# A change to a kernel

A Trainium2 kernel in Tile. Each change is traced through the code before it is run; then its result is given, and at the end why.

## The inputs

From the reference program:

~~~python
D_MODEL = 1024
BATCH = 1
SEQ = 256
DEPTH = 2
GRID_W = 64
CTX_LEN = 256
MLSTM_HEADS = 4
MLSTM_HEAD_DIM = D_MODEL // MLSTM_HEADS
D_MLSTM = MLSTM_HEADS * MLSTM_HEAD_DIM
MLSTM_CHUNK = 64
QK_CONV = 5
N_GATES = 2 * 2 * MLSTM_HEADS
FOURIER_GROUPS = 4
D_FOURIER = D_MODEL
FOURIER_GROUP_DIM = D_FOURIER // FOURIER_GROUPS
D_CONV = D_MODEL
DW_KERNEL = 31
D_FF = 2816
N_BRANCH = 3
D_BRANCH = D_MODEL
ALPHA = (2 * DEPTH) ** 0.25
BETA = (8 * DEPTH) ** -0.25
LN_EPS = 1e-5
IN_SIZES = (D_MLSTM, D_MLSTM, D_MLSTM, N_GATES, D_MLSTM, D_FOURIER, D_CONV, D_CONV, N_BRANCH * D_MODEL)
N_IN = sum(IN_SIZES)
N_QKVG = 3 * D_MLSTM + N_GATES
kernel_name = "hybrid_mlstm_fnet_conformer_prefix_dit"
_drawn_inputs = setup_inputs
def setup_inputs(seed: int = 0) -> dict:
    key = jax.random.key(seed)
    ks = jax.random.split(key, 24)
    nrm = lambda k, s: jax.random.normal(k, s, dtype=jnp.float32)
    i_bias = 0.1 * nrm(ks[10], (DEPTH, 2, 1, MLSTM_HEADS))
    f_bias = jnp.linspace(3.0, 6.0, MLSTM_HEADS, dtype=jnp.float32) + 0.1 * nrm(ks[11], (DEPTH, 2, 1, MLSTM_HEADS))
    return {
        "x": nrm(ks[0], (BATCH, SEQ, D_MODEL)),
        "c": nrm(ks[1], (BATCH, D_MODEL)),
        "ctx": nrm(ks[2], (BATCH, CTX_LEN, D_MODEL)),
        "c_ctx": nrm(ks[3], (D_MODEL,)),
        "w_ada": nrm(ks[4], (DEPTH, D_MODEL, 9 * D_MODEL)) * (0.5 * D_MODEL ** -0.5),
        "b_ada": 0.02 * nrm(ks[5], (DEPTH, 9 * D_MODEL)),
        "ln_g": 1.0 + 0.02 * nrm(ks[6], (DEPTH, 3, D_MODEL)),
        "ln_b": 0.02 * nrm(ks[7], (DEPTH, 3, D_MODEL)),
        "ffn_w1": nrm(ks[8], (DEPTH, 2, D_MODEL, D_FF)) * D_MODEL ** -0.5,
        "ffn_w3": nrm(ks[9], (DEPTH, 2, D_MODEL, D_FF)) * D_MODEL ** -0.5,
        "ffn_w2": nrm(ks[12], (DEPTH, 2, D_FF, D_MODEL)) * (D_FF ** -0.5 * BETA),
        "w_in": nrm(ks[13], (DEPTH, D_MODEL, N_IN)) * D_MODEL ** -0.5,
        "b_gates": jnp.concatenate([i_bias, f_bias], axis=2).reshape(DEPTH, N_GATES),
        "qk_conv_w": nrm(ks[14], (DEPTH, QK_CONV, 2 * D_MLSTM)) * QK_CONV ** -0.5,
        "mh_norm_g": 1.0 + 0.02 * nrm(ks[15], (DEPTH, D_MLSTM)),
        "dw_w": nrm(ks[16], (DEPTH, DW_KERNEL, D_CONV)) * DW_KERNEL ** -0.5,
        "dw_b": 0.02 * nrm(ks[17], (DEPTH, D_CONV)),
        "conv_norm_g": 1.0 + 0.02 * nrm(ks[18], (DEPTH, D_CONV)),
        "conv_norm_b": 0.02 * nrm(ks[19], (DEPTH, D_CONV)),
        "w_branch": nrm(ks[20], (DEPTH, N_BRANCH, D_BRANCH, D_MODEL)) * D_BRANCH ** -0.5,
        "w_out": nrm(ks[21], (DEPTH, D_MODEL, D_MODEL)) * (D_MODEL ** -0.5 * BETA),
    }
def setup_inputs(seed=0):
    import zlib
    import numpy as np
    out = dict(_drawn_inputs(seed))
    spreads = {}
    factors = {'ctx': 2.706,
     'c_ctx': 3.442,
     'b_ada': 5.534,
     'mh_norm_g': 49.999,
     'dw_b': 8.0,
     'conv_norm_g': 38.649,
     'conv_norm_b': 36.773}
    for name, (base, spread) in spreads.items():
        noise = np.random.default_rng([zlib.crc32(name.encode()), seed]).standard_normal(out[name].shape)
        drawn = base * np.exp(spread * noise) if base else spread * noise
        out[name] = jnp.asarray(drawn.astype(out[name].dtype))
    for name, factor in factors.items():
        out[name] = (out[name] * factor).astype(out[name].dtype)
    return out
~~~

## The kernel

This version passes the check below.

~~~python
import math
from contextlib import ExitStack
import numpy as np
import concourse.bass as bass
from concourse import mybir
F32 = mybir.dt.float32
F32R = mybir.dt.float32r
AF = mybir.ActivationFunctionType
ALU = mybir.AluOpType
PSUM = bass.MemoryType.PSUM
L = 2
P = 128
D = 1024
KT = 8
TX = 256
NH = 4
DH = 256
FF = 2816
FT = 22
GROUPS = [range(0, 6), range(6, 14), range(14, 22)]
QKC = 5
DWC = 31
ALPHA = (2 * L) ** 0.25
EPS = 1e-5
GRID_W = 64
C_ADA = 0
C_LNG = 72
C_LNB = 96
C_QK = 120
C_MH = 200
C_DW = 208
C_DWB = 456
C_CNG = 464
C_CNB = 472
C_BG = 480
NPC = 481
T_Q, T_K, T_O, T_F, T_CV, T_CG, T_MG = 0, 8, 16, 24, 32, 40, 48
NST = 72
XR = slice(0, TX)
CR = slice(TX, 2 * TX)
def hybrid_kernel(tc, x, ctx, pos, cc, wada, pcol, w1, w3, w2a, w2b, wst, wv, wg, wbr, wout, dfc, dft, idn, out):
    nc = tc.nc
    es = ExitStack()
    cst = es.enter_context(tc.tile_pool(name="cst", bufs=1))
    wp = es.enter_context(tc.tile_pool(name="wp", bufs=4))
    sp = es.enter_context(tc.tile_pool(name="sp", bufs=1))
    sm = es.enter_context(tc.tile_pool(name="sm", bufs=1))
    mmp = es.enter_context(tc.tile_pool(name="mmp", bufs=4, space=PSUM))
    atp = es.enter_context(tc.tile_pool(name="atp", bufs=4, space=PSUM))
    drp = es.enter_context(tc.tile_pool(name="drp", bufs=1, space=bass.MemoryType.DRAM))
    cnt = [0]
    def nm(s):
        cnt[0] += 1
        return f"{s}_{cnt[0]}"
    def slot(name, w=512, dt=F32):
        return sp.tile([P, 516], dt, tag="S", bufs=NS, name=nm(name))[:, :w]
    def aslot(name, w=512, dt=F32):
        return sp.tile([P, 516], dt, tag="A", bufs=NA, name=nm(name))[:, :w]
    def own(name, bufs, w=512, full=512):
        return sp.tile([P, full], F32, tag=name, bufs=bufs, name=nm(name))[:, :w]
    def small(name, w, bufs=1):
        return sm.tile([P, w], F32, tag=name, bufs=bufs, name=nm(name))
    def bank(pool, name):
        return pool.tile([P, 512], F32, tag="ps", name=nm(name))
    act = nc.scalar.activation
    V = nc.vector
    PE = nc.tensor
    ident = cst.tile([P, P], F32, name="ident")
    nc.sync.dma_start(out=ident, in_=idn)
    sc = cst.tile([P, KT, 32], F32, name="sc")
    cct = cst.tile([P, KT, 2], F32, name="cct")
    nc.sync.dma_start(out=cct, in_=cc)
    pc = cst.tile([P, L, NPC], F32, name="pc")
    onem = cst.tile([P, P], F32, name="onem")
    nc.gpsimd.memset(onem, 1.0 / D)
    ones = cst.tile([P, TX], F32, name="ones")
    nc.gpsimd.memset(ones, 1.0)
    mhalf = cst.tile([P, 8], F32, name="mhalf")
    nc.gpsimd.memset(mhalf, -0.5)
    nc.gpsimd.memset(sc, 0.0)
    act(sc[:, :, 0:2], cct, AF.Silu)
    RT = cst.tile([P, 512], F32, name="RT")
    RM = cst.tile([P, 512], F32, name="RM")
    RMh = cst.tile([P, 512], F32R, name="RMh")
    RMl = cst.tile([P, 512], F32R, name="RMl")
    identr = cst.tile([P, P], F32R, name="identr")
    V.tensor_copy(identr, ident)
    me = cst.tile([P, 2], F32, name="me")
    nc.gpsimd.memset(RT, 0.0)
    nc.gpsimd.memset(RM, 0.0)
    nc.gpsimd.memset(me, 0.0)
    ada = [cst.tile([P, 9, 2, KT], F32, name=f"ada{l}") for l in range(L)]
    mod = [cst.tile([P, 3, 2, 2, KT], F32, name=f"mod{l}") for l in range(L)]
    lng = cst.tile([P, L, 2, 24], F32, name="lng")
    qkw = cst.tile([P, L, 80], F32, name="qkw")
    dww = cst.tile([P, L, 256], F32, name="dww")
    mhg = cst.tile([P, L, KT], F32, name="mhg")
    def col(l, c):
        return pc[:, l, c:c + 1]
    def prep_params():
        for l in range(L):
            V.tensor_scalar(lng[:, l, 0, :], pc[:, l, C_LNG:C_LNG + 24], ALPHA, None, op0=ALU.mult)
            V.tensor_scalar(lng[:, l, 1, :], pc[:, l, C_LNB:C_LNB + 24], ALPHA, None, op0=ALU.mult)
            V.tensor_copy(qkw[:, l, 0:40], pc[:, l, C_QK:C_QK + 40])
            V.tensor_scalar(qkw[:, l, 40:80], pc[:, l, C_QK + 40:C_QK + 80], DH ** -0.5, None, op0=ALU.mult)
            V.tensor_scalar(dww[:, l, 0:248], pc[:, l, C_DW:C_DW + 248], 0.5, None, op0=ALU.mult)
            V.tensor_scalar(mhg[:, l, :], pc[:, l, C_MH:C_MH + 8], 0.5, None, op0=ALU.mult)
    queue = []
    busy = [False]
    def bg(n):
        if busy[0]:
            return
        busy[0] = True
        while n > 0 and queue:
            try:
                next(queue[0])
                n -= 1
            except StopIteration:
                queue.pop(0)
        busy[0] = False
    def flush():
        while queue:
            bg(1)
    rate = [0.0]
    debt = [0.0]
    def tick():
        debt[0] += rate[0]
        n = int(debt[0])
        debt[0] -= n
        bg(n)
    def wchunk(src, w=1024):
        tick()
        with tc.high_priority(offset=PRE):
            raw = wp.tile([P, 1024], F32, tag="raw", bufs=NR, name=nm("raw"))[:, :w]
            nc.sync.dma_start(out=raw, in_=src)
            hi = wp.tile([P, 1024], F32R, tag="hi", bufs=NW, name=nm("whi"))[:, :w]
            lo = wp.tile([P, 1024], F32R, tag="lo", bufs=NW, name=nm("wlo"))[:, :w]
            act(hi, raw, AF.Copy)
            V.tensor_tensor(lo, raw, hi.bitcast(F32), op=ALU.subtract)
        return hi, lo
    def split_into(h, l, src):
        act(h, src, AF.Copy)
        V.tensor_tensor(l, src, h.bitcast(F32), op=ALU.subtract)
    def mm3(ps, W, X, ks, cs, first=True, last=True):
        n = len(ks)
        for i, kt in enumerate(ks):
            wh = W[0][:, i * P:(i + 1) * P]
            wl = W[1][:, i * P:(i + 1) * P]
            xh, xl = X[kt][0][:, cs], X[kt][1][:, cs]
            PE.matmul(ps, wh, xh, start=first and i == 0, stop=False)
            PE.matmul(ps, wh, xl, start=False, stop=False)
            PE.matmul(ps, wl, xh, start=False, stop=last and i == n - 1)
    def proj(tiles, X, nk, T, halves):
        parts = [XR, CR] if halves and T == 512 else [slice(0, T)]
        for r in parts:
            for ps, W, *x_only in tiles:
                if r == XR or not any(x_only):
                    mm3(ps[:, r], W, X, range(nk), r)
    def streams(T):
        return [(0, XR)] if T == TX else [(0, XR), (1, CR)]
    def ada_job(l, v):
        ps = bank(atp, "adaps")
        for kt in range(KT):
            raw = wp.tile([P, 1024], F32, tag="raw", bufs=NR, name=nm("araw"))
            nc.sync.dma_start(out=raw, in_=wada[l, kt * P:(kt + 1) * P, v * D:(v + 1) * D])
            for j in range(4):
                PE.matmul(ps[32 * j:32 * j + 32, 0:256], sc[:, kt, :], raw[:, 256 * j:256 * j + 256],
                          start=kt == 0, stop=kt == KT - 1)
            yield
        rows = own("adar", 1, 256, 256)
        act(rows, ps[:, 0:256], AF.Copy)
        pt = bank(atp, "adat")
        for hf in range(2):
            PE.transpose(pt[:, hf * P:(hf + 1) * P], rows[:, hf * P:(hf + 1) * P], ident)
        view = pt[:, 0:256].rearrange("p (hf j q) -> p j hf q", hf=2, j=4)
        for s in range(2):
            V.tensor_tensor(ada[l][:, v, s, :].rearrange("p (j hf) -> p j hf", hf=2), view[:, :, :, s],
                            pc[:, l, C_ADA + 8 * v:C_ADA + 8 * v + 8].rearrange("p (j hf) -> p j hf", hf=2),
                            op=ALU.add)
        sub, kind = divmod(v, 3)
        if kind == 2 and sub != 1:
            V.tensor_scalar(ada[l][:, v, :, :], ada[l][:, v, :, :], 0.5, None, op0=ALU.mult)
        if kind == 1:
            for s in range(2):
                sh, scl = ada[l][:, v - 1, s, :], ada[l][:, v, s, :]
                A, B = mod[l][:, sub, 0, s, :], mod[l][:, sub, 1, s, :]
                pl, ps_ = (l, sub - 1) if sub else (l - 1, 2)
                g = pc[:, pl, C_LNG + 8 * ps_:C_LNG + 8 * ps_ + 8]
                b = pc[:, pl, C_LNB + 8 * ps_:C_LNB + 8 * ps_ + 8]
                V.scalar_tensor_tensor(A, scl, 1.0, g, op0=ALU.add, op1=ALU.mult)
                V.scalar_tensor_tensor(B, scl, 1.0, b, op0=ALU.add, op1=ALU.mult)
                V.tensor_tensor(B, B, sh, op=ALU.add)
        yield
    def modcol(l, sub, which, s, dt):
        return mod[l][:, sub, which, s, dt:dt + 1]
    def gatecol(l, sub, s, dt):
        return ada[l][:, 3 * sub + 2, s, dt:dt + 1]
    class Norm:
        def __init__(self):
            self.acc = {}
        def add(self, s, y):
            if s not in self.acc:
                a = self.acc[s] = own("acc", 2)
                act(a[:, 256:512], y, AF.Square)
                V.tensor_copy(a[:, 0:256], y)
                return
            a = self.acc[s]
            q = own("sq", 2, 256, 256)
            act(q, y, AF.Square)
            V.tensor_tensor(a[:, 0:256], a[:, 0:256], y, op=ALU.add)
            V.tensor_tensor(a[:, 256:512], a[:, 256:512], q, op=ALU.add)
        def stats(self, s):
            ps = bank(atp, "lnps")
            PE.matmul(ps, onem, self.acc[s], start=True, stop=True)
            tr = own("lnT", 1)
            V.transpose(tr, ps)
            v = tr.rearrange("p (b j) -> p b j", j=32)
            red = small("lnred", 16, 2)
            V.tensor_tensor(red[:, 0:8], v[:, 0:8, 0], v[:, 0:8, 0], op=ALU.mult)
            V.scalar_tensor_tensor(red[:, 8:16], v[:, 8:16, 0], EPS, red[:, 0:8], op0=ALU.add, op1=ALU.subtract)
            rr = small("lnrr", 16, 2)
            nc.gpsimd.tensor_tensor(rr[:, 0:8], red[:, 8:16], mhalf, op=ALU.pow)
            V.scalar_tensor_tensor(rr[:, 8:16], v[:, 0:8, 0], -1.0, rr[:, 0:8], op0=ALU.mult, op1=ALU.mult)
            bc = own("lnbc", 2)
            V.transpose(bc.rearrange("p (b j) -> p b j", j=32), rr.unsqueeze(2).to_broadcast([P, 16, 32]))
            return bc
    def norm_tile(bc, y):
        V.tensor_tensor(y, y, bc[:, 0:256], op=ALU.mult)
        V.tensor_tensor(y, y, bc[:, 256:512], op=ALU.add)
    def new_operand(T):
        return [(slot("opH", T, F32R), slot("opL", T, F32R)) for _ in range(KT)]
    def modulate(src, U, dt, l, sub, s, r):
        u = own("u", 3, 256, 256)
        act(u, src, AF.Identity, scale=modcol(l, sub, 0, s, dt), bias=modcol(l, sub, 1, s, dt))
        split_into(U[dt][0][:, r], U[dt][1][:, r], u)
    def ln_close(bc, s, r, ys, nxt, U):
        for dt in range(KT):
            y = ys[dt][:, r]
            norm_tile(bc, y)
            modulate(y, U, dt, nxt[0], nxt[1], s, r)
    later = []
    def rescale(ys, l, j, T):
        for dt in range(KT):
            y = ys[dt][:, 0:T]
            act(y, y, AF.Identity, scale=lng[:, l, 0, 8 * j + dt:8 * j + dt + 1],
                bias=lng[:, l, 1, 8 * j + dt:8 * j + dt + 1])
    def run_later():
        while later:
            later.pop(0)()
    def ln_output(N, ys, l, j):
        bc = N.stats(0)
        hs = []
        for dt in range(KT):
            y = ys[dt][:, XR]
            norm_tile(bc, y)
            act(y, y, AF.Identity, scale=col(l, C_LNG + 8 * j + dt), bias=col(l, C_LNB + 8 * j + dt))
            if dt % 4 == 3:
                for tt in range(2):
                    ps = bank(atp, "outps")
                    for i in range(4):
                        PE.transpose(ps[:, i * P:(i + 1) * P], ys[dt - 3 + i][:, tt * P:(tt + 1) * P], ident)
                    o = aslot("outs")
                    act(o, ps, AF.Copy)
                    nc.sync.dma_start(out=out[tt * P:(tt + 1) * P, (dt - 3) * P:(dt + 1) * P], in_=o)
    def residual(ps, ys, dt, l, sub, s, r, psr):
        V.scalar_tensor_tensor(ys[dt][:, r], ps[:, psr], gatecol(l, sub, s, dt), ys[dt][:, r],
                               op0=ALU.mult, op1=ALU.add)
    def closing(srcs, ys, l, sub, T, get_chunk, X, ks, nxt, post):
        N = Norm()
        tail = TAIL if T == 512 else 0
        U = None
        for dt in range(KT - tail):
            ps = bank(mmp, "clo")
            mm3(ps[:, 0:T], get_chunk(dt), X, ks, slice(0, T))
            for s, r in streams(T):
                residual(ps, ys, dt, l, sub, s, r, r)
                N.add(s, ys[dt][:, r])
        bcs = {}
        if tail:
            W = {dt: get_chunk(dt) for dt in range(KT - tail, KT)}
            for s, r in streams(T):
                for dt in range(KT - tail, KT):
                    ps = bank(mmp, "clo")
                    mm3(ps[:, 0:256], W[dt], X, ks, r)
                    residual(ps, ys, dt, l, sub, s, r, slice(0, 256))
                    N.add(s, ys[dt][:, r])
                bcs[s] = N.stats(s)
        if nxt is None:
            ln_output(N, ys, l, sub)
            return None
        U = new_operand(T)
        for s, r in streams(T):
            ln_close(bcs[s] if s in bcs else N.stats(s), s, r, ys, nxt, U)
        later.append(lambda: rescale(ys, l, sub, T))
        return U
    def ffn(l, i, X, ys, T, nxt):
        sub = 2 * i
        G = {}
        def gated(fts, halves=False):
            tiles = []
            for ft in fts:
                for n, w in enumerate((w1, w3)):
                    W = ready[ft][n] if ft in ready else wchunk(w[l, i, ft])
                    tiles.append((bank(mmp, "ffps"), W))
                ready.pop(ft, None)
            proj(tiles, X, KT, T, halves)
            for n, ft in enumerate(fts):
                p1, p3 = tiles[2 * n][0], tiles[2 * n + 1][0]
                sg = aslot("sg", T)
                act(sg, p1[:, 0:T], AF.Silu)
                V.tensor_tensor(sg, p3[:, 0:T], sg, op=ALU.mult)
                G[ft] = (aslot("gh", T, F32R), slot("gl", T, F32R))
                split_into(G[ft][0], G[ft][1], sg)
        gated([0, 1], True)
        run_later()
        for ft in range(2, 7):
            gated([ft])
        for gi, grp in enumerate(GROUPS):
            def chunk(dt):
                if gi == 0:
                    return wchunk(w2a[l, i, dt], 768)
                return wchunk(w2b[l, i, gi - 1, dt])
            if gi == 2:
                U = closing(None, ys, l, sub, T, chunk, G, list(grp), nxt, None)
                break
            for dt in range(KT):
                ps = bank(mmp, "w2ps")
                mm3(ps[:, 0:T], chunk(dt), G, list(grp), slice(0, T))
                for s, r in streams(T):
                    residual(ps, ys, dt, l, sub, s, r, r)
            for ft in grp:
                del G[ft]
            for ft in range(grp[-1] + 2, min(grp[-1] + 10, FT)):
                gated([ft])
        return U
    def conv_taps(dst, src, wcols, n, T):
        dv = dst.rearrange("p (s t) -> p s t", t=TX)
        sv = src.rearrange("p (s t) -> p s t", t=TX)
        for j in range(n):
            o = j - n // 2
            if o == 0:
                continue
            a, b = max(0, -o), TX - max(0, o)
            V.scalar_tensor_tensor(dv[:, :, a:b], sv[:, :, a + o:b + o], wcols[:, j:j + 1], dv[:, :, a:b],
                                   op0=ALU.mult, op1=ALU.add)
            yield
    def mixer(l, X, ys, nxt):
        TQ = 512 if l == 0 else TX
        last = l == L - 1
        hs = drp.tile([KT, P, TQ], F32, name=f"hs{l}")
        cs = drp.tile([KT, P, TQ], F32, name=f"cs{l}")
        pg = bank(mmp, "gps")
        first = [(pg, wchunk(wg[l]))]
        early = {}
        for t in (T_K, T_K + 1, T_Q):
            early[t] = bank(mmp, "qk")
            first.append((early[t], wchunk(wst[l, t]), t == T_Q and last))
        proj(first, X, KT, 512, True)
        run_later()
        for dt in range(KT):
            nc.sync.dma_start(out=hs[dt], in_=ys[dt][:, 0:TQ])
        gs = aslot("gs")
        act(gs, pg, AF.Identity, bias=col(l, C_BG))
        lf = aslot("lf")
        mn = aslot("mn")
        act(lf, gs, AF.Abs)
        act(lf, lf, AF.Exp, scale=-1.0)
        act(lf, lf, AF.Ln, bias=ones[:, 0:1])
        V.tensor_scalar(mn, gs, 0.0, None, op0=ALU.min)
        V.tensor_tensor(lf, mn, lf, op=ALU.subtract)
        RF = aslot("RF")
        for s, r in ((1, CR), (0, XR)):
            for d in range(2):
                q = 64 * d
                def rev(ap):
                    return ap[:, ::-1] if d else ap
                V.tensor_tensor_scan(rev(RF[q:q + 4, r]), ones[q + 32:q + 36, :], rev(lf[q + 32:q + 36, r]), 0.0,
                                     op0=ALU.mult, op1=ALU.add)
                V.tensor_tensor(RT[q:q + 4, r], gs[q:q + 4, r], RF[q:q + 4, r], op=ALU.subtract)
                V.tensor_tensor_scan(rev(RM[q:q + 4, r]), rev(RT[q:q + 4, r]), rev(RT[q:q + 4, r]),
                                     0.0 if s else me[q:q + 4, 0:1], op0=ALU.max, op1=ALU.max)
                V.tensor_tensor(RT[q + 32:q + 36, r], RF[q:q + 4, r], RM[q:q + 4, r], op=ALU.add)
                if s:
                    e = r.start if d else r.stop - 1
                    V.tensor_tensor(me[q:q + 4, 0:1], RF[q:q + 4, e:e + 1], RM[q:q + 4, e:e + 1], op=ALU.add)
                    V.tensor_copy(me[q:q + 4, 1:2], RF[q:q + 4, e:e + 1])
        pt = bank(atp, "gt")
        for tt in range(4):
            PE.transpose(pt[:, tt * P:(tt + 1) * P], RT[:, tt * P:(tt + 1) * P], ident)
        pv = pt.rearrange("p (t d q) -> p t d q", t=4, d=2)
        acol = small("acol", 32).rearrange("p (t d h) -> p t d h", t=4, d=2)
        enm = small("enm", 32).rearrange("p (t d h) -> p t d h", t=4, d=2)
        V.tensor_copy(acol, pv[:, :, :, 0:4])
        act(enm, pv[:, :, :, 32:36], AF.Exp, scale=-1.0)
        split_into(RMh, RMl, RM)
        E = small("E", 8)
        idv = ident.rearrange("p (d q) -> p d q", d=2)[:, :, 0:4]
        V.tensor_scalar(E.rearrange("p (d h) -> p d h", d=2), idv, me[:, 1:2], None, op0=ALU.mult)
        pe = bank(atp, "pe")
        PE.matmul(pe[:, 0:8], ones[:, 0:P], E, start=True, stop=True)
        fend = small("fend", 8)
        V.tensor_copy(fend, pe[:, 0:8])
        actx = small("actx", 16).rearrange("p (t d h) -> p t d h", t=2, d=2)
        for t in range(2):
            V.tensor_tensor(actx[:, t], acol[:, 2 + t], fend.rearrange("p (d h) -> p d h", d=2), op=ALU.add)
        NC = Norm()
        def conv_job(dt):
            pcv = bank(mmp, "cv")
            proj([(pcv, wchunk(wst[l, T_CV + dt]))], X, KT, TQ, False)
            yield
            pcg = bank(mmp, "cg")
            proj([(pcg, wchunk(wst[l, T_CG + dt]))], X, KT, TQ, False)
            yield
            z = own("cz", 1, TQ)
            act(z, pcg[:, 0:TQ], AF.Tanh, scale=0.5)
            V.scalar_tensor_tensor(z, z, 1.0, pcv[:, 0:TQ], op0=ALU.add, op1=ALU.mult)
            y = own("cy", 1, TQ)
            wc = dww[:, l, 31 * dt:31 * dt + 31]
            act(y, z, AF.Identity, scale=wc[:, 15:16], bias=col(l, C_DWB + dt))
            for n, _ in enumerate(conv_taps(y, z, wc, DWC, TQ)):
                if n % 2:
                    yield
            for s, r in streams(TQ):
                NC.add(s, y[:, r])
            nc.sync.dma_start(out=cs[dt], in_=y)
            yield
        for dt in range(KT):
            queue.append(conv_job(dt))
        rate[0] = 136.0 / 60
        Ha = [slot("ha", TQ) for _ in range(KT)]
        Vt = {}
        def qk_tile(t, tile, T):
            if t + tile in early:
                ps = early.pop(t + tile)
            else:
                ps = bank(mmp, "qk")
                proj([(ps, wchunk(wst[l, t + tile]))], X, KT, T, False)
            o = slot("qk", T)
            w = qkw[:, l, 5 * (t + tile):5 * (t + tile) + 5]
            act(o, ps[:, 0:T], AF.Identity, scale=w[:, 2:3])
            for _ in conv_taps(o, ps[:, 0:T], w, QKC, T):
                pass
            return o
        def v_pair(hp):
            Ws = [wchunk(wv[l, hp, c]) for c in range(4)]
            for t0 in (0, 2):
                pss = [bank(mmp, "v") for _ in range(2)]
                for kt in range(KT):
                    wh, wl = (w[:, (kt % 2) * 512:(kt % 2) * 512 + 512] for w in Ws[kt // 2])
                    for ps, tt in zip(pss, (t0, t0 + 1)):
                        xh, xl = (a[:, tt * P:(tt + 1) * P] for a in X[kt])
                        PE.matmul(ps, xh, wh, start=kt == 0, stop=False)
                        PE.matmul(ps, xh, wl, start=False, stop=False)
                        PE.matmul(ps, xl, wh, start=False, stop=kt == KT - 1)
                for ps, tt in zip(pss, (t0, t0 + 1)):
                    v = slot("v", 516)
                    vv = v.rearrange("p (h e) -> p h e", h=2)
                    act(vv[:, :, 0:256], ps.rearrange("p (h e) -> p h e", h=2), AF.Copy)
                    V.tensor_scalar(vv[:, :, 256:258], vv[:, :, 0:2], 1.0, 1.0, op0=ALU.min, op1=ALU.max)
                    Vt[2 * hp, tt] = v[:, 0:257]
                    Vt[2 * hp + 1, tt] = v[:, 258:515]
        def attend(h, s, qT, kT, so):
            c0 = TX * s
            def scores(k0):
                ps = bank(atp, "pS")
                for st in range(2):
                    for kt in range(2):
                        PE.matmul(ps[:, st * 256:(st + 1) * 256], kT[kt][:, k0 + st * P:k0 + (st + 1) * P],
                                  qT[kt][:, c0:c0 + 256], start=kt == 0, stop=kt == 1)
                return ps
            pS = scores(c0)
            pC = scores(TX) if s == 0 else None
            lay = [[(0, 0, 256), (256, 128, 128)], [(0, 0, 128), (128, 0, 256)]]
            Pm, Pc = [], []
            for d in range(2):
                pb = bank(atp, "pb")
                pick = identr[:, 64 * d + h:64 * d + h + 1].to_broadcast([P, P])
                PE.matmul(pb[:, 0:256], pick, RMh[:, c0:c0 + 256], start=True, stop=False)
                PE.matmul(pb[:, 0:256], pick, RMl[:, c0:c0 + 256], start=False, stop=True)
                if s == 0:
                    w = aslot("pc")
                    for st in range(2):
                        act(w[:, st * 256:(st + 1) * 256], pb[:, 0:256], AF.Exp, scale=-1.0,
                            bias=actx[:, st, d, h:h + 1])
                    V.tensor_tensor(w, pC, w, op=ALU.mult)
                    Pc.append(w)
                pm = aslot("pm", 384)
                for st, (c, t, n) in enumerate(lay[d]):
                    act(pm[:, c:c + n], pb[:, t:t + n], AF.Exp, scale=-1.0, bias=acol[:, 2 * s + st, d, h:h + 1])
                    dc = c + (st * P - t)
                    sgn = -1 if d else 1
                    nc.gpsimd.affine_select(pm[:, dc:dc + P], pm[:, dc:dc + P], pattern=[[sgn, P]],
                                            compare_op=ALU.is_ge, fill=0.0, base=0, channel_multiplier=-sgn)
                    V.tensor_tensor(pm[:, c:c + n], pS[:, st * 256 + t:st * 256 + t + n], pm[:, c:c + n], op=ALU.mult)
                Pm.append(pm)
            hh = aslot("hh")
            for tt in range(2):
                ho = hh[:, tt * 256:(tt + 1) * 256]
                rc = small("rc", 2, 4)
                for d in range(2):
                    pn = bank(atp, "pn")
                    terms = []
                    for st, (c, t, n) in enumerate(lay[d]):
                        if t <= tt * P < t + n:
                            cc_ = c + tt * P - t
                            terms.append((Pm[d][:, cc_:cc_ + P], Vt[h, 2 * s + st]))
                    if s == 0:
                        for st in range(2):
                            terms.append((Pc[d][:, st * 256 + tt * P:st * 256 + (tt + 1) * P], Vt[h, 2 + st]))
                    for n, (a, b) in enumerate(terms):
                        PE.matmul(pn[:, 0:257], a, b, start=n == 0, stop=n == len(terms) - 1)
                    act(rc[:, d:d + 1], pn[:, 256:257], AF.Abs)
                    V.tensor_scalar(rc[:, d:d + 1], rc[:, d:d + 1], enm[:, 2 * s + tt, d, h:h + 1], None, op0=ALU.max)
                    V.reciprocal(rc[:, d:d + 1], rc[:, d:d + 1])
                    if d == 0:
                        act(ho, pn[:, 0:256], AF.Copy, scale=rc[:, 0:1])
                    else:
                        V.scalar_tensor_tensor(ho, pn[:, 0:256], rc[:, 1:2], ho, op0=ALU.mult, op1=ALU.add)
                st6 = small("st6", 6, 4)
                mv = small("mv", 2, 4)
                V.bn_stats(st6, ho)
                V.bn_aggr(mv, st6)
                rs = small("rs", 2, 4)
                V.tensor_scalar(rs[:, 0:1], mv[:, 1:2], EPS, None, op0=ALU.add)
                nc.gpsimd.tensor_tensor(rs[:, 1:2], rs[:, 0:1], mhalf[:, 0:1], op=ALU.pow)
                V.tensor_scalar(ho, ho, mv[:, 0:1], rs[:, 1:2], op0=ALU.subtract, op1=ALU.mult)
            pT = bank(atp, "pT")
            for vt in range(2):
                for tt in range(2):
                    PE.transpose(pT[:, vt * 256 + tt * P:vt * 256 + tt * P + P],
                                 hh[:, tt * 256 + vt * P:tt * 256 + vt * P + P], ident)
            for vt in range(2):
                V.tensor_tensor(Ha[2 * h + vt][:, c0:c0 + 256], pT[:, vt * 256:(vt + 1) * 256],
                                so[vt][:, c0:c0 + 256], op=ALU.mult)
        for h in range(NH):
            kT = [qk_tile(T_K, 2 * h + i, 512) for i in range(2)]
            if h % 2 == 0:
                v_pair(h // 2)
            qT = [qk_tile(T_Q, 2 * h + i, TQ) for i in range(2)]
            so = []
            for i in range(2):
                dt = 2 * h + i
                ps = bank(mmp, "o")
                proj([(ps, wchunk(wst[l, T_O + dt]))], X, KT, TQ, False)
                o = slot("so", TQ)
                act(o, ps[:, 0:TQ], AF.Tanh, scale=0.5)
                act(o, o, AF.Identity, scale=mhg[:, l, dt:dt + 1], bias=mhg[:, l, dt:dt + 1])
                so.append(o)
            for s, r in reversed(streams(TQ)):
                attend(h, s, qT, kT, so)
        merged = [None] * KT
        def branch(b, H):
            for dt in range(KT):
                pm_ = bank(mmp, "mg")
                proj([(pm_, wchunk(wst[l, T_MG + 8 * b + dt]))], X, KT, TQ, False)
                th = aslot("th", TQ)
                act(th, pm_[:, 0:TQ], AF.Tanh, scale=0.5)
                pb_ = bank(mmp, "br")
                proj([(pb_, wchunk(wbr[l, b, dt]))], H, KT, TQ, False)
                if b == 0:
                    merged[dt] = slot("mrg", TQ)
                    V.scalar_tensor_tensor(merged[dt], th, 1.0, pb_[:, 0:TQ], op0=ALU.add, op1=ALU.mult)
                else:
                    V.scalar_tensor_tensor(th, th, 1.0, pb_[:, 0:TQ], op0=ALU.add, op1=ALU.mult)
                    V.tensor_tensor(merged[dt], merged[dt], th, op=ALU.add)
        def operand_of(src):
            U = []
            for dt in range(KT):
                U.append((slot("opH", TQ, F32R), slot("opL", TQ, F32R)))
                split_into(U[dt][0], U[dt][1], src[dt])
            return U
        branch(0, operand_of(Ha))
        del Ha
        def table(src, w):
            raw = aslot("tabr", w)
            nc.sync.dma_start(out=raw, in_=src)
            t = (aslot("tabh", w, F32R), aslot("tabl", w, F32R))
            split_into(t[0], t[1], raw)
            return t
        chan = table(dfc, 512)
        time = [table(dft[:, k, :], 516) for k in range(2)]
        cosr = aslot("cosr")
        nc.sync.dma_start(out=cosr.rearrange("p (k t) -> p k t", k=2), in_=dft[:, :, 0:TX])
        mid = aslot("mid")
        nc.gpsimd.memset(mid, 0.0)
        Hb = [None] * KT
        for g in range(4):
            fT = []
            for i in range(2):
                ps = bank(mmp, "f")
                proj([(ps, wchunk(wst[l, T_F + 2 * g + i]))], X, KT, TQ, False)
                f = (aslot("fh", TQ, F32R), aslot("fl", TQ, F32R))
                split_into(f[0], f[1], ps[:, 0:TQ])
                fT.append(f)
            Hb[g] = (slot("opH", TQ, F32R), slot("opL", TQ, F32R))
            Hb[4 + g] = (slot("opH", TQ, F32R), slot("opL", TQ, F32R))
            for s, r in streams(TQ):
                pq = []
                ps = bank(atp, "pq")
                for tt in range(2):
                    o = ps[:, tt * 256:(tt + 1) * 256]
                    for ct in range(2):
                        fh, fl = (a[:, s * TX + tt * P:s * TX + (tt + 1) * P] for a in fT[ct])
                        ch, cl = (a[:, ct * 256:(ct + 1) * 256] for a in chan)
                        PE.matmul(o, fh, ch, start=ct == 0, stop=False)
                        PE.matmul(o, fh, cl, start=False, stop=False)
                        PE.matmul(o, fl, ch, start=False, stop=ct == 1)
                for tt in range(2):
                    o = ps[:, tt * 256:(tt + 1) * 256]
                    t = aslot("pq", 512, F32R)
                    hi, lo = t[:, 0:256], t[:, 256:512]
                    V.tensor_copy(mid[:, (2 * s + tt) * P + 32 * g:(2 * s + tt) * P + 32 * g + 1], o[:, P:P + 1])
                    act(hi[:, 0:P], o[:, 0:P], AF.Copy)
                    act(hi[:, P:256], o[:, P:256], AF.Copy, scale=-1.0)
                    V.tensor_tensor(lo[:, 0:P], o[:, 0:P], hi[:, 0:P].bitcast(F32), op=ALU.subtract)
                    V.scalar_tensor_tensor(lo[:, P:256], o[:, P:256], -1.0, hi[:, P:256].bitcast(F32),
                                           op0=ALU.mult, op1=ALU.subtract)
                    z = t.bitcast(F32).rearrange("p (a b) -> p a b", a=2)[:, :, P:P + 1]
                    nc.gpsimd.memset(z, 0.0)
                    pq.append((hi, lo))
                ps = bank(atp, "hb")[:, 0:TX + 2]
                n = 0
                for tt in range(2):
                    for part in range(2):
                        ph, pl = (a[:, part * P:(part + 1) * P] for a in pq[tt])
                        ch, cl = (a[:, part * 258:(part + 1) * 258] for a in time[tt])
                        PE.matmul(ps, ph, ch, start=n == 0, stop=False)
                        PE.matmul(ps, ph, cl, start=False, stop=False)
                        PE.matmul(ps, pl, ch, start=False, stop=n == 3)
                        n += 1
                fwd, bwd = ps[:, 0:TX], ps[:, 1:TX + 1][:, ::-1]
                split_into(Hb[g][0][:, r], Hb[g][1][:, r], fwd)
                split_into(Hb[4 + g][0][:, r], Hb[4 + g][1][:, r], bwd)
        ps = bank(atp, "mid")
        for s, r in streams(TQ):
            for tt in range(2):
                PE.matmul(ps[:, r], mid[:, (2 * s + tt) * P:(2 * s + tt + 1) * P], cosr[:, tt * 256:(tt + 1) * 256],
                          start=tt == 0, stop=tt == 1)
        rows = (aslot("midh", TQ, F32R), aslot("midl", TQ, F32R))
        split_into(rows[0], rows[1], ps[:, 0:TQ])
        for g in range(4):
            for part in range(2):
                nc.sync.dma_start(out=Hb[4 + g][part][0:1, :].bitcast(F32),
                                  in_=rows[part][32 * g:32 * g + 1, :].bitcast(F32))
        branch(1, Hb)
        del Hb
        flush()
        rate[0] = 0.0
        bcs = [NC.stats(s) for s, r in streams(TQ)]
        Hc = []
        for dt in range(KT):
            y = aslot("cn", TQ)
            nc.sync.dma_start(out=y, in_=cs[dt])
            for s, r in streams(TQ):
                norm_tile(bcs[s], y[:, r])
            act(y, y, AF.Silu, scale=col(l, C_CNG + dt), bias=col(l, C_CNB + dt))
            hc = (slot("opH", TQ, F32R), slot("opL", TQ, F32R))
            split_into(hc[0], hc[1], y)
            Hc.append(hc)
        branch(2, Hc)
        del Hc
        M = []
        ys = []
        for dt in range(KT):
            m = (slot("opH", TQ, F32R), slot("opL", TQ, F32R))
            act(m[0], merged[dt], AF.Copy, scale=0.5)
            V.scalar_tensor_tensor(m[1], merged[dt], 0.5, m[0].bitcast(F32), op0=ALU.mult, op1=ALU.subtract)
            M.append(m)
            merged[dt] = None
            y = slot("y", TQ)
            nc.sync.dma_start(out=y, in_=hs[dt])
            ys.append(y)
        U = closing(None, ys, l, 1, TQ, lambda dt: wchunk(wout[l, dt]), M, range(KT), nxt, None)
        return U, ys
    U = new_operand(512)
    ys = [slot("y") for _ in range(KT)]
    ready = {}
    for half in range(2):
        ps = bank(atp, "adaps")
        for kt in range(KT):
            raw = wp.tile([P, 1024], F32, tag="raw", bufs=NR, name=nm("araw"))
            nc.sync.dma_start(out=raw.rearrange("p (v c) -> p v c", v=2),
                              in_=wada[0, kt * P:(kt + 1) * P, 0:2 * D].rearrange("k (v c) -> k v c", v=2)
                              [:, :, 512 * half:512 * half + 512])
            for j in range(4):
                PE.matmul(ps[32 * j:32 * j + 32, 0:256], sc[:, kt, :], raw[:, 256 * j:256 * j + 256],
                          start=kt == 0, stop=kt == KT - 1)
        if half == 0:
            nc.sync.dma_start(out=pc, in_=pcol)
        k4 = slice(4 * half, 4 * half + 4)
        dts = range(4 * half, 4 * half + 4)
        for dt in dts:
            nc.sync.dma_start(out=ys[dt][:, XR], in_=x[:, dt, :])
            nc.sync.dma_start(out=ys[dt][:, CR], in_=ctx[:, dt, :])
            p = own("sq", 2, 256, 256)
            nc.sync.dma_start(out=p, in_=pos[:, dt, :])
            V.tensor_tensor(ys[dt][:, XR], ys[dt][:, XR], p, op=ALU.add)
        rows = own("adar", 1, 256, 256)
        act(rows, ps[:, 0:256], AF.Copy)
        pt = bank(atp, "adat")
        for hf in range(2):
            PE.transpose(pt[:, hf * P:(hf + 1) * P], rows[:, hf * P:(hf + 1) * P], ident)
        view = pt[:, 0:256].rearrange("p (hf v j q) -> p v j hf q", hf=2, v=2, j=2)
        for v in range(2):
            bias = pc[:, 0, C_ADA + 8 * v + 4 * half:C_ADA + 8 * v + 4 * half + 4]
            for s in range(2):
                V.tensor_tensor(ada[0][:, v, s, k4].rearrange("p (j hf) -> p j hf", hf=2), view[:, v, :, :, s],
                                bias.rearrange("p (j hf) -> p j hf", hf=2), op=ALU.add)
        for s in range(2):
            V.tensor_scalar(mod[0][:, 0, 0, s, k4], ada[0][:, 1, s, k4], 1.0, None, op0=ALU.add)
            V.tensor_copy(mod[0][:, 0, 1, s, k4], ada[0][:, 0, s, k4])
        for dt in dts:
            for s, r in streams(512):
                modulate(ys[dt][:, r], U, dt, 0, 0, s, r)
        ready[half] = [wchunk(w[0, 0, half]) for w in (w1, w3)]
    for dt in range(KT):
        act(ys[dt], ys[dt], AF.Copy, scale=ALPHA)
    prep_params()
    queue.extend(ada_job(0, v) for v in range(2, 9))
    rate[0] = 1.0
    U = ffn(0, 0, U, ys, 512, (0, 1))
    flush()
    rate[0] = 0.0
    U, ys = mixer(0, U, ys, (0, 2))
    queue.extend(ada_job(1, v) for v in range(9))
    rate[0] = 1.25
    U = ffn(0, 1, U, ys, 512, (1, 0))
    flush()
    U = ffn(1, 0, U, ys, 512, (1, 1))
    U, ys = mixer(1, U, ys, (1, 2))
    ffn(1, 1, U, ys, TX, None)
    es.close()
NS = 41
NA = 13
NR = 4
NW = 5
PRE = 200
HP = 300
TAIL = 4
def _tiles(w, cols):
    *lead, K, M = w.shape
    n = len(lead)
    a = w.reshape(*lead, K // P, P, M // cols, cols)
    a = a.transpose(*range(n), n + 2, n + 1, n, n + 3)
    return np.ascontiguousarray(a).reshape(*lead, M // cols, P, K // P * cols)
def _cols(a):
    *lead, K = a.shape
    a = a.reshape(*lead, K // P, P)
    return np.moveaxis(a, -1, 0)
def _sincos(rows, cols, d):
    quarter = d // 4
    f = np.float32
    omega = f(1.0) / (f(10000.0) ** (np.arange(quarter, dtype=f) / f(quarter)))
    r = np.arange(rows, dtype=f)[:, None] * omega
    c = np.arange(cols, dtype=f)[:, None] * omega
    re = np.concatenate([np.sin(r), np.cos(r)], axis=-1)
    ce = np.concatenate([np.sin(c), np.cos(c)], axis=-1)
    emb = np.concatenate([np.broadcast_to(re[:, None, :], (rows, cols, d // 2)),
                          np.broadcast_to(ce[None, :, :], (rows, cols, d // 2))], axis=-1)
    return emb.reshape(rows * cols, d).astype(f)
def _feature_major(a):
    return np.ascontiguousarray(a.T.reshape(KT, P, -1).transpose(1, 0, 2))
def layout(i):
    i = {k: np.asarray(v) for k, v in i.items()}
    a = {}
    a["x"] = _feature_major(i["x"][0])
    a["ctx"] = _feature_major(i["ctx"][0])
    a["pos"] = _feature_major(_sincos(TX // GRID_W, GRID_W, D))
    a["cc"] = np.ascontiguousarray(np.stack([_cols(i["c"][0]), _cols(i["c_ctx"])], axis=-1))
    a["wada"] = np.ascontiguousarray(i["w_ada"])
    pc = np.zeros((P, L, NPC), np.float32)
    pc[:, :, C_ADA:C_ADA + 72] = _cols(i["b_ada"])
    pc[:, :, C_LNG:C_LNG + 24] = _cols(i["ln_g"]).reshape(P, L, 24)
    pc[:, :, C_LNB:C_LNB + 24] = _cols(i["ln_b"]).reshape(P, L, 24)
    pc[:, :, C_QK:C_QK + 80] = _cols(i["qk_conv_w"]).transpose(0, 1, 3, 2).reshape(P, L, 80)
    pc[:, :, C_MH:C_MH + 8] = _cols(i["mh_norm_g"])
    pc[:, :, C_DW:C_DW + 248] = _cols(i["dw_w"]).transpose(0, 1, 3, 2).reshape(P, L, 248)
    pc[:, :, C_DWB:C_DWB + 8] = _cols(i["dw_b"])
    pc[:, :, C_CNG:C_CNG + 8] = _cols(i["conv_norm_g"])
    pc[:, :, C_CNB:C_CNB + 8] = _cols(i["conv_norm_b"])
    g = np.zeros((L, D, P), np.float32)
    for n in range(4):
        pc[32 * n:32 * n + 4, :, C_BG] = i["b_gates"][:, 4 * n:4 * n + 4].T
        g[:, :, 32 * n:32 * n + 4] = i["w_in"][:, :, 3 * D + 4 * n:3 * D + 4 * n + 4]
    a["pcol"] = pc
    a["w1"] = _tiles(i["ffn_w1"], P)
    a["w3"] = _tiles(i["ffn_w3"], P)
    w2 = i["ffn_w2"]
    a["w2a"] = _tiles(w2[:, :, 0:6 * P], P)
    a["w2b"] = np.ascontiguousarray(_tiles(w2[:, :, 6 * P:].reshape(L, 2, 2, 8 * P, D), P))
    w_in = i["w_in"]
    o = 3 * D + 16
    keep = [w_in[:, :, 0:2 * D], w_in[:, :, o:]]
    a["wst"] = np.concatenate([_tiles(w, P) for w in keep], axis=1)
    v = w_in[:, :, 2 * D:3 * D].reshape(L, 4, 2, P, 2, 512)
    a["wv"] = np.ascontiguousarray(v.transpose(0, 4, 1, 3, 2, 5)).reshape(L, 2, 4, P, 1024)
    a["wg"] = _tiles(g, P)[:, 0]
    k = np.arange(P)
    own = np.concatenate([256 * q + k for q in range(4)] + [256 * q + np.where(k, 256 - k, P) for q in range(4)])
    wb = np.array(i["w_branch"])
    wb[:, 1] = wb[:, 1, own]
    a["wbr"] = _tiles(wb, P)
    a["wout"] = _tiles(i["w_out"], P)
    n = np.arange(TX)
    ang = 2 * math.pi * ((n[:, None] * n[None, :]) % TX) / TX
    cos, sin = (f(ang).astype(np.float32) / np.float32(16) for f in (np.cos, np.sin))
    a["dfc"] = np.concatenate([cos[:, 0:P + 1], sin[:, 1:P]], axis=1).reshape(2, P, 256).transpose(1, 0, 2).reshape(P, 512)
    tab = np.concatenate([cos, cos[:, 0:2], sin, sin[:, 0:2]], axis=1)
    a["dft"] = tab.reshape(2, P, 516).transpose(1, 0, 2)
    a["idn"] = np.eye(P, dtype=np.float32)
    return {k: np.ascontiguousarray(v) for k, v in a.items()}
NAMES = ["x", "ctx", "pos", "cc", "wada", "pcol", "w1", "w3", "w2a", "w2b", "wst", "wv", "wg", "wbr", "wout", "dfc",
         "dft", "idn"]
def kernel(**inputs):
    import concourse.bacc as bacc
    from concourse.bass_utils import run_bass_kernel_spmd
    from concourse.tile import TileContext
    arrays = {f"in_{k}_dram": v for k, v in layout(inputs).items()}
    nc = bacc.Bacc("TRN2", target_bir_lowering=False, num_devices=1)
    aps = []
    for k in NAMES:
        v = arrays[f"in_{k}_dram"]
        aps.append(nc.dram_tensor(f"in_{k}_dram", v.shape, mybir.dt.from_np(v.dtype), kind="ExternalInput").ap())
    o = nc.dram_tensor("out_0_dram", (TX, D), F32, kind="ExternalOutput").ap()
    with TileContext(nc) as tc:
        hybrid_kernel(tc, *aps, o)
    r = run_bass_kernel_spmd(nc, [arrays], core_ids=[0])
    return r.results[0]["out_0_dram"].reshape(1, TX, D)
~~~

## The check

Each version is built for the chip and then run in the instruction-level simulator with its race detector on. The run must end, and the outputs must be finite and agree with the reference within bounds. A version can fail by a data race, a semaphore race, a deadlock, NaN or inf, wrong values, a read of memory that it has not written, or a refusal by the build. The simulator fills memory that was never written with NaN and refuses most reads of bytes that still belong to an earlier tile. Tile gives a tile its slot at its first write; tiles of one tag take their slots in the order in which the code first writes them, while other ready work may be reordered; a deadlock over slots is found when the kernel is built. The race detector takes semaphore waits and drains, with what follows from them, as order. Queue order serves between TensorE's matmuls and transposes, except in the row-tile case below; on another engine it does not order a compute instruction's write after an earlier compute instruction's read, whatever the distance. It also counts as data races, when nothing orders them, two engines on one PSUM bank and 32-partition quadrant, reads included; two matmuls from different row tiles of one tiling mode into one bank and quadrant; and two Pool instructions in which different Q7 cores both read or both write the same 16 partitions, the cores being counted from each operand's start partition. A wait on an engine's compute instruction covers its earlier compute instructions. Most reads of SBUF or PSUM bytes last written under another tensor's name are refused, padding included.

## Change 1, to the kernel above

~~~diff
--- before.py
+++ after.py
@@ -71,6 +71,7 @@
     cct = cst.tile([P, KT, 2], F32, name="cct")
     nc.sync.dma_start(out=cct, in_=cc)
     pc = cst.tile([P, L, NPC], F32, name="pc")
+    pw = aslot("pw", 272).rearrange("p (k c) -> p k c", k=4)
     onem = cst.tile([P, P], F32, name="onem")
     nc.gpsimd.memset(onem, 1.0 / D)
     ones = cst.tile([P, TX], F32, name="ones")
@@ -311,7 +312,7 @@
                 V.tensor_tensor(sg, p3[:, 0:T], sg, op=ALU.mult)
                 G[ft] = (aslot("gh", T, F32R), slot("gl", T, F32R))
                 split_into(G[ft][0], G[ft][1], sg)
-        gated([0, 1], True)
+        gated([0, 1], not ready)
         run_later()
         for ft in range(2, 7):
             gated([ft])
@@ -677,6 +678,8 @@
     ready = {}
     for half in range(2):
         ps = bank(atp, "adaps")
+        k4 = slice(4 * half, 4 * half + 4)
+        dts = range(4 * half, 4 * half + 4)
         for kt in range(KT):
             raw = wp.tile([P, 1024], F32, tag="raw", bufs=NR, name=nm("araw"))
             nc.sync.dma_start(out=raw.rearrange("p (v c) -> p v c", v=2),
@@ -685,16 +688,18 @@
             for j in range(4):
                 PE.matmul(ps[32 * j:32 * j + 32, 0:256], sc[:, kt, :], raw[:, 256 * j:256 * j + 256],
                           start=kt == 0, stop=kt == KT - 1)
-        if half == 0:
-            nc.sync.dma_start(out=pc, in_=pcol)
-        k4 = slice(4 * half, 4 * half + 4)
-        dts = range(4 * half, 4 * half + 4)
-        for dt in dts:
-            nc.sync.dma_start(out=ys[dt][:, XR], in_=x[:, dt, :])
-            nc.sync.dma_start(out=ys[dt][:, CR], in_=ctx[:, dt, :])
-            p = own("sq", 2, 256, 256)
-            nc.sync.dma_start(out=p, in_=pos[:, dt, :])
-            V.tensor_tensor(ys[dt][:, XR], ys[dt][:, XR], p, op=ALU.add)
+            if kt % 2:
+                dt = 4 * half + kt // 2
+                nc.sync.dma_start(out=ys[dt][:, XR], in_=x[:, dt, :])
+                nc.sync.dma_start(out=ys[dt][:, CR], in_=ctx[:, dt, :])
+                yv = ys[dt][:, XR].rearrange("p (r c) -> p r c", c=GRID_W)
+                pv = pw[:, dt, 0:4].unsqueeze(2) if half == 0 else pw[:, dt - 4, 4:4 + GRID_W].unsqueeze(1)
+                V.tensor_tensor(yv, yv, pv.to_broadcast([P, 4, GRID_W]), op=ALU.add)
+            if half == 0 and kt == 1:
+                nc.sync.dma_start(out=pw, in_=pos)
+                nc.sync.dma_start(out=pc, in_=pcol)
+            if half == 1 and kt in (3, 7):
+                ready[1].append(wchunk((w1, w3)[kt // 4][0, 0, 1]))
         rows = own("adar", 1, 256, 256)
         act(rows, ps[:, 0:256], AF.Copy)
         pt = bank(atp, "adat")
@@ -712,7 +717,9 @@
         for dt in dts:
             for s, r in streams(512):
                 modulate(ys[dt][:, r], U, dt, 0, 0, s, r)
-        ready[half] = [wchunk(w[0, 0, half]) for w in (w1, w3)]
+        if half == 0:
+            ready[0] = [wchunk(w[0, 0, 0]) for w in (w1, w3)]
+            ready[1] = []
     for dt in range(KT):
         act(ys[dt], ys[dt], AF.Copy, scale=ALPHA)
     prep_params()
@@ -755,9 +762,7 @@
     c = np.arange(cols, dtype=f)[:, None] * omega
     re = np.concatenate([np.sin(r), np.cos(r)], axis=-1)
     ce = np.concatenate([np.sin(c), np.cos(c)], axis=-1)
-    emb = np.concatenate([np.broadcast_to(re[:, None, :], (rows, cols, d // 2)),
-                          np.broadcast_to(ce[None, :, :], (rows, cols, d // 2))], axis=-1)
-    return emb.reshape(rows * cols, d).astype(f)
+    return np.concatenate([re.T.reshape(4, P, rows), ce.T.reshape(4, P, cols)], axis=2).transpose(1, 0, 2).astype(f)
 def _feature_major(a):
     return np.ascontiguousarray(a.T.reshape(KT, P, -1).transpose(1, 0, 2))
 def layout(i):
@@ -765,7 +770,7 @@
     a = {}
     a["x"] = _feature_major(i["x"][0])
     a["ctx"] = _feature_major(i["ctx"][0])
-    a["pos"] = _feature_major(_sincos(TX // GRID_W, GRID_W, D))
+    a["pos"] = _sincos(TX // GRID_W, GRID_W, D)
     a["cc"] = np.ascontiguousarray(np.stack([_cols(i["c"][0]), _cols(i["c_ctx"])], axis=-1))
     a["wada"] = np.ascontiguousarray(i["w_ada"])
     pc = np.zeros((P, L, NPC), np.float32)
~~~

### Trace

1. The diff, hunk by hunk.
 - Setup: `pw = aslot("pw", 272)` viewed as `[P, 4, 68]`, tag "A" of pool `sp`, bufs 13.
 - `ffn`: `gated([0, 1], True)` becomes `gated([0, 1], not ready)`, which changes the column split of `proj`.
 - Startup loop, head: `k4` and `dts` move above the `kt` loop.
 - Startup loop, body: loads of `ys` and the position add move inside `for kt` at odd `kt`; the `pw` and `pc` loads come at half 0, kt 1; `ready[1]` is filled at half 1, kt 3 and 7. The `p` tile of tag "sq" goes away here.
 - After modulate: only half 0 sets `ready[0]`, and `ready[1] = []`.
 - `_sincos` returns a `[128, 4, 68]` table, and `layout` passes it directly as `pos`.

2. Shapes of the table. `re` is (4, 512), so `re.T.reshape(4, P, rows)` is (4, 128, 4). `ce.T.reshape(4, P, cols)` is (4, 128, 64). Concatenation on axis 2 gives (4, 128, 68), and the transpose gives (128, 4, 68). The tile view has 272 / 4 = 68 columns per k. Both agree, and the final `ascontiguousarray` makes the DRAM copy dense.

3. Do the values match the old embedding? The old one had features 0..511 from the row part and 512..1023 from the column part. Tile dt 0..3 therefore needs `re` features 128*dt + p, which is `pw[:, dt, 0:4]`. Tile dt 4..7 needs `ce` features 128*(dt-4) + p, which is `pw[:, dt - 4, 4:68]`. Token t = 64*r + c, and `yv` is split with c = 64, r = 4. The row case broadcasts [P,4,1] and the column case [P,1,64], both to [P,4,64]. Half 0 covers dt 0..3 and half 1 dt 4..7. The arithmetic is right, given that the bytes are in `pw`.

4. Operand legality of the add: `yv` and `pw` are SBUF fp32, both starting at partition 0, so the two inputs share a quadrant. A step of 0 in a free dimension is an ordinary element step. The Trainium skill's SBUF page takes partitions from dim 0 alone, and dim 0 here is the full 128 rows. Nothing is out of bounds.

5. Who writes `pw` before its first read? The only write is `nc.sync.dma_start(out=pw, in_=pos)`, under `if half == 0 and kt == 1:`. The reads are in the block `if kt % 2:`, through `pv = pw[:, dt, 0:4].unsqueeze(2)` and the `V.tensor_tensor(yv, yv, pv.to_broadcast(...))`. The trips by hand:
 - half 0, kt 0: matmuls only; neither condition holds.
 - half 0, kt 1: matmuls; `kt % 2` is 1, dt = 0 + 1 // 2 = 0. `ys[0]` is loaded with x and ctx, then the vector add reads `pw[:, 0, 0:4]`. Only after that does the second `if` issue the load of `pw`, followed by the load of `pc`.
 - half 0, kt 3: dt = 1 reads `pw[:, 1, 0:4]`, after the load.
 - half 0, kt 7: dt = 3, after the load.
 - half 1, kt 1: dt = 4 reads `pw[:, 0, 4:68]`; kt 7: dt = 7 reads `pw[:, 3, 4:68]`, both after the load.
 So the dt = 0 add comes before the load in program order.

6. Can another line supply these bytes? The tile is created at setup without a memset, and the call itself writes nothing. No other statement names `pw`. Tag "A" has had no earlier writer: `table`, `sg` and the others come later. Does the scheduler move the load ahead of the read? Dependencies follow the traced order, so the later write is ordered after the earlier read (write after read), not before it. A slot is even given only at the first write, which comes after this read. The read of `pw[:, 0, 0:4]` thus has no producer on any schedule. Its consumer `ys[0][:, XR]` feeds `modulate` and the residual stream.

7. The moved `pc` load: is it read in time? Its first reads are `bias` after the `kt` loop of half 0, and the load is at kt 1 of that half. That order is kept, and `prep_params` is later still.

8. `ready` and `gated`: at half 0, `ready[0]` receives the w1 and w3 chunks for ft 0 and `ready[1]` becomes an empty list. At half 1, kt = 3 gives index 0 (w1) and kt = 7 gives index 1 (w3), so `ready[1]` holds [w1, w3] before `ffn`. Four hi and four lo chunks are live against NW = 5. Raw tiles rotate through NR = 4, each released after its split or its matmuls. In `ffn(0, 0)` `ready` is non-empty, hence halves is False and `parts` is `[slice(0, 512)]`; four banks of `mmp` are taken, as before. In later `ffn` calls both keys have been popped, so halves is True again. `tick` in the new `wchunk` calls adds 0.0 to `debt` and does nothing.

9. The matmuls of the unsplit form: each `ps[:, 0:512]` is one 2 KiB bank, with `start` on the first of 24 and `stop` on the last. The group is alone in its bank, so nothing clears its bits midway.

10. Space: `pw` takes one slot of tag "A", whose 13 slots exist already. Its last reader is half 1, kt 7, before the first `sg`, so the slot is returned and the tag gains no pressure. The two "sq" buffers are still used by `Norm`. No growth arises.

11. Weighing. The table, broadcasts, `ready` handling and banks all hold. One fault stands: at half 0, kt 1 the vector add reads the first four columns of `pw` before the only statement that fills them. It is certain on every schedule and sits almost at the start of the kernel. The expected form is a refused or NaN-filled read of memory never written; a NaN further on would only be its consequence, and a build-time complaint about a tile without a slot is the less likely appearance of the same fault.

Verdict before the run: it reads memory that it has not written, or goes out of bounds (chance of passing: 3 in 100).

### Result

The version read memory that it had not written, or went out of bounds.

~~~text
RuntimeError: Attempt to read data for sbuf tensor pw_1_81 (id: 10) accessed memory that's uninitialized
~~~

## Trying a fix

Step 5 found this fault. The tensor `pw_1_81` in the message is the tile `pw`: the add of half 0, `kt` 1, `dt` 0 reads it before its only load. The load must precede that add, so its block moves above `if kt % 2:`.

~~~diff
--- before.py
+++ after.py
@@ -689,4 +689,7 @@
                 PE.matmul(ps[32 * j:32 * j + 32, 0:256], sc[:, kt, :], raw[:, 256 * j:256 * j + 256],
                           start=kt == 0, stop=kt == KT - 1)
+            if half == 0 and kt == 1:
+                nc.sync.dma_start(out=pw, in_=pos)
+                nc.sync.dma_start(out=pc, in_=pcol)
             if kt % 2:
                 dt = 4 * half + kt // 2
@@ -696,7 +699,4 @@
                 pv = pw[:, dt, 0:4].unsqueeze(2) if half == 0 else pw[:, dt - 4, 4:4 + GRID_W].unsqueeze(1)
                 V.tensor_tensor(yv, yv, pv.to_broadcast([P, 4, GRID_W]), op=ALU.add)
-            if half == 0 and kt == 1:
-                nc.sync.dma_start(out=pw, in_=pos)
-                nc.sync.dma_start(out=pc, in_=pcol)
             if half == 1 and kt in (3, 7):
                 ready[1].append(wchunk((w1, w3)[kt // 4][0, 0, 1]))
~~~

The load now fills all 272 columns of `pw` before the first add, and Tile makes every add wait for it. No tile, slot or bank is added: `pw` takes one of 13 free slots, and four weight pairs stay live against NW = 5. What remains is a fault that the early stop hid, in the broadcast operands or the unsplit first projection; neither looks likely. Chance of passing: 93 in 100.

The patched version passed the check.

The pass confirms the read after the load, and the table, broadcasts and unsplit projection as run together. It proves none of those hunks alone, and the patched version was not run on a chip. The patch cures the fault: it adds only the needed wait of the first add on the load and keeps the whole change. The `pw` load could equally stand in the setup, beside that of `cct`.

## Why change 1 failed

The deciding rule is in the stated check and step 6: dependencies follow program order, so a load written below a read is placed after it, and most reads of bytes never written, this vector add's among them, are refused. Before the change each `p` tile was loaded from `pos` directly above its own add.

The fault would also be there on a chip (not run): the add for dt 0 would take whatever its SBUF bytes held, and unless those happened to be the right values, all 256 x tokens would get a wrong position term in the first 128 features.

The trace in hindsight. The forecast was right. Step 5 decided it, by running kt 1 by hand; step 6 closed the other sources. The counts in steps 2, 5 and 9 hold: 272 / 4 = 68, dt 0 at half 0, kt 1 and dt 7 at half 1, kt 7, 3 × 8 = 24 matmuls per bank. The message settles step 11's doubt about form: a refused uninitialized read, not a build complaint. The patched version's pass supports steps 2, 3, 8 and 10 under the simulator, since it keeps the same table, broadcasts, `ready` handling and tag "A" slot.

To carry over. When a load is moved into a loop beside its first consumer, run the first trip in which the consumer reads and check that the load stands above that read in program order, in that trip or in an earlier one. Standing in the same trip is not enough.
